# A change to a kernel

A Trainium2 kernel in raw Bass. Each change is traced through the code before it is run; then its result is given, and at the end why.

## The inputs

From the reference program:

~~~python
D_MODEL = 1024
BATCH = 1
SEQ = 256
DEPTH = 2
N_MIXERS = 2
N_RET = (DEPTH + 1) // 2
N_LRU = DEPTH // 2
RET_HEADS = D_MODEL // 256
RET_DK = 256
RET_DV = 2 * RET_DK
RET_QK_W = RET_HEADS * RET_DK
RET_V_W = RET_HEADS * RET_DV
RET_CHUNK = 128
ROPE_BASE = 10000.0
LRU_WIDTH = 1536
LRU_BLOCK = 256
LRU_BLOCKS = LRU_WIDTH // LRU_BLOCK
LRU_CONV = 4
LRU_C = 8.0
D_FF = ((8 * D_MODEL // 3 + 255) // 256) * 256
NORM_EPS = 1e-6
DEPTH_2 = 1
GRID_W = 64
CTX_LEN = 256
D_SSD = D_MODEL
SSD_HEADDIM = 64
SSD_HEADS = D_SSD // SSD_HEADDIM
SSD_GROUPS = 4
SSD_HEADS_PER_GROUP = SSD_HEADS // SSD_GROUPS
SSD_STATE = 128
CONV_W = 5
CHUNK = 128
CONV_DIM = D_SSD + 2 * SSD_GROUPS * SSD_STATE
D_FOURIER = D_MODEL // 2
FOURIER_GROUPS = 4
FOURIER_CH = D_FOURIER // FOURIER_GROUPS
D_MIX = D_SSD + D_FOURIER
D_PROJ = D_SSD + CONV_DIM + 2 * SSD_HEADS + D_FOURIER
N_EXPERT_GROUPS = 4
EXPERTS_PER_GROUP = 8
N_EXPERTS = N_EXPERT_GROUPS * EXPERTS_PER_GROUP
TOP_K_INNER = 2
def setup_inputs(seed=0):
    out = dict(first_inputs(seed))
    for name, value in second_inputs(seed + 1).items():
        if name != "x":
            out[name + "_2"] = value
    return out
def setup_inputs(seed=0):
    import zlib
    import numpy as np
    out = dict(_drawn_inputs(seed))
    spreads = {}
    factors = {'lru_gate_b': 14.461,
     'ctx_2': 4.232,
     'norm1_2': 2.885,
     'conv_b_2': 8.0,
     'd_skip_2': 200.0,
     'ssd_norm_2': 3.546,
     'b_rg_2': 21.957,
     'b_re_2': 18.345,
     'norm2_2': 3.251}
    for name, (base, spread) in spreads.items():
        noise = np.random.default_rng([zlib.crc32(name.encode()), seed]).standard_normal(out[name].shape)
        drawn = base * np.exp(spread * noise) if base else spread * noise
        out[name] = jnp.asarray(drawn.astype(out[name].dtype))
    for name, factor in factors.items():
        out[name] = (out[name] * factor).astype(out[name].dtype)
    return out
~~~

## The kernel

This version passes the check below. Parts that the changes do not touch are left out, as marked.

~~~python
from contextlib import ExitStack
import numpy as np
import concourse.bass as bass
from concourse import mybir
F32 = mybir.dt.float32
F32R = mybir.dt.float32r
I32 = mybir.dt.int32
ALU = mybir.AluOpType
ACT = mybir.ActivationFunctionType
AX_X = mybir.AxisListType.X
P = 128
T = 256
D = 1024
KD = D // P
# ... lines 15 to 18 left out
KL = LW // P
# ... lines 20 to 24 left out
KX, KB = D // P, SG_ * SN // P
# ... lines 26 to 40 left out
STAT, MODB = 6, 7
STRIP = 32
MODS = 12
_VEC = [("norm_g", 8 * KD), ("lconv_w", LCONV * KL), ("lconv_b", KL), ("lgate_b", 2 * KL), ("a_param", KL),
        ("b_mod", 6 * KD), ("norm1", KD), ("conv_w", CONV * 16), ("conv_b", 16), ("d_skip", KD), ("ssd_norm", KD),
        ("norm2", KD), ("final", KD), ("c", 2 * KD), ("b_route", NG + NE), ("dt_bias", 1), ("a_log", 1),
        ("eps", 1), ("desc", NJ), ("forward", 1), ("backward", 1), ("fold", 2)]
# ... lines 48 to 156 left out
def two_blocks(nc, a, out):
    ctx = ExitStack()
    with ctx:
# ... lines 160 to 165 left out
        def sem(name):
            return ctx.enter_context(nc.semaphore(name))
        ps = ctx.enter_context(nc.psum_tensor("ps", [P, 8, 512], F32))
# ... lines 169 to 171 left out
        ones = sb("ones", [P, P])
# ... lines 173 to 192 left out
        flat_cst = cst[:, :]
        lnb, rstd = lr2[:, 0, :], lr2[:, 1, :]
# ... lines 195 to 202 left out
        def col(name, i=0, n=1, rows=P):
            return vec[0:rows, VOFF[name][0] + i:VOFF[name][0] + i + n]
# ... lines 205 to 213 left out
        decay = at(1024, HEADS, 384, of=flat_cst)
# ... lines 215 to 219 left out
        sg_hi, sg_lo = over("work", 0, "sg_hi", KV, T), over("work", 8192, "sg_lo", KV, T)
        MIX0 = CHUNK_AT["mix_out"][0]
        def set_of(n):
            return (n - MIX0) % SPLIT if n >= MIX0 else n % SPLIT
        def part_hi(n):
            return w_hi[set_of(n)]
        def part_lo(n):
            return w_lo[set_of(n)]
        def set_free(n):
            return MIX0 if MIX0 <= n < MIX0 + SPLIT else n - SPLIT + 1
        sq2, scaled_up = at(6180, KD, T), at(13312, 2, T)
        upad, uc, gy, li = at(0, KL, LPAD + T), at(3108, KL, T), at(6180, KL, T), at(9256, KL, T)
        la = at(0, KL, T)
        lr_tail = at(12328, KL - KD, T)
        sp4, nsp4 = small[:, 96:96 + KL], small[:, 108:108 + KL]
        lsp = at(120, 3, KL, of=small)
        half_bias = small[:, 504:504 + 2 * KL]
        go_hi, go_lo = over("work", 0, "go_hi", KL, T), over("work", 9256, "go_lo", KL, T)
# ... lines 238 to 243 stand in the diff
        b_ctx = at(4608, KB, T)
        def xs_both(m):
            lo, hi = m % 4 * T, 1536 + m * T
            return at(lo, 2, hi - lo)[:, :, 0:T]
        xs_tok, b_tok = at(5632, 4, D), at(9728, 2, KB * P)
        mix = at(10752, KX + FG, T)
        h0 = at(0, SG_, 512, of=flat_sq)
        dtx, dtc = act2[0:ND, :, 0:T], lr2[0:ND, :, :]
        dta, dtb, scr = (x[0:ND] for x in (at(1024, 2, T), at(10752, 2, T), at(2048, 2, T, of=flat_cst)))
        wfour = act2[:, :, T:2 * T]
        spec = at(2048, 2, T, of=flat_cst)
        elog, sneg, stot = small[0:ND, 161:162], small[0:ND, 160:161], small[0:ND, 162:163]
        tok6 = at(256, 6, ND, of=small)
        xw = cut(ring[SLOT[DENSE - 1]][:, :], 4, D)
        decm = at(0, 4, 768, of=flat_hm)
        ce_at = [at(3072 + 512 * i, 512, of=flat_hm) for i in range(2)] + [at(512 * i, 512, of=flat_cst) for i in range(2)]
        xf, xb = xs_tok[:, 0:2, :], xs_tok[:, 2:4, :]
        cbx = at(0, 2, 2, 384)
        ysq = [at(9728, 512), at(10240, 512), at(2048, 512, of=flat_cst), at(0, 512, of=flat_sq)]
        ccs = cst[:, 0:256]
        clx, slx = at(256, 2, T, of=flat_cst), at(768, 2, T, of=flat_cst)
        smask = at(1280, 2, 384, of=flat_cst)
# ... lines 266 to 274 left out
        t_hi, t_lo = over("HM", KD * T, "t_hi", 2, D), over("work", 11600, "t_lo", 2, D)
        logits = at(288, 2, NG + NE)
        posP, gateP = at(7360, NE // 4 + 1, 8), at(7432, NE // 4 + 1, 8)
        msk, gw, pos1 = at(512, 2, NE), at(576, 2, NE), at(640, 2, NE)
        rt = at(704, 24, 64)
        S2, SGb, SGt = over("work", 2240, "S2", 2, 2, T), at(3264, 2, 2, T), over("work", 4288, "SGt", 2, T)
        xg = at(7504, 2, KD, T)
        gs, hs, hT = at(4800, FE), at(5312, FE), at(6848, KE, P)
        yp_hi, yp_lo = over("work", 5824, "yp_hi", D), over("HM", 0, "yp_lo", D)
        gcol = at(448, 2, 1, of=small)
        slot_full = [sem(f"slot_full{i}") for i in range(RING)]
        x_in = [sem(f"x_in{j}") for j in range(4)]
        first_in = [sem(f"first_in{j}") for j in range(4)]
        slot_used = [sem(f"slot_used{i}") for i in range(RING)]
        bank_full = [sem(f"bank_full{i}") for i in range(ROT)]
        bank_read = [sem(f"bank_read{i}") for i in range(ROT)]
        s = {n: sem(n) for n in (
            "ld_vec", "rtok_full", "rtok_ready", "g_ready", "gate_hi", "gate_lo",  "ld_glob", "ld_ret", "ld_ssd", "ld_ctx", "ld_wdt", "ld_wfour", "ld_route", "four_hi_ready", "y_hi_ready", "y_lo_ready", "dev_ready", "rtk_ready", "bias_ready",
# ... lines 293 to 299 stand in the diff
            "hs_ready", "ht_full", "ht_ready", "y_full", "yp_ready", "ylo_ready", "thi_ready", "gcol_ready", "out_done", "held_in", "dve_step", "act_step")}
        def bank(t):
            return ps[:, t % ROT, :]
        def await_room(pe, t):
            if t >= ROT:
                pe.wait_ge(bank_read[t % ROT], t // ROT)
        def await_full(eng, t):
            eng.wait_ge(bank_full[t % ROT], t // ROT + 1)
        def await_read(eng, t):
            eng.wait_ge(bank_read[t % ROT], t // ROT + 1)
        def chunks_by(name, j):
            first, count = CHUNK_AT[name]
            if name == "ret_v":
                return first + 4 * (j + 1) + 2
            if name == "ret_out" or name.startswith("ffn_out"):
                return min(first + -(-2 * (j + 1) * (KV if name == "ret_out" else KF) // BPC) + 2, CHUNK_AT["mix_out"][0])
            if name in OUTER and j < 4:
                return first + 10 + j // 2
# ... lines 318 to 342 left out
        def _(sp):
# ... lines 344 to 373 left out
            for n in range(RING):
                if EXPERT_SLOT[n] == PART_SLOT:
                    sp.wait_ge(s["h_ready"], KD)
                    first = 0
                    for x in (flat_cst, act2[:, :, :].rearrange("p a b -> p (a b)"), lr2[:, :, :].rearrange("p a b -> p (a b)")):
# ... lines 379 to 401 left out
        def _(pool):
            steps = [0]
            def settle(x):
                x.then_inc(s["pool_step"], 1)
                steps[0] += 1
                pool.wait_ge(s["pool_step"], steps[0])
            def sum_squares(i):
                for j in range(1, 4):
                    pool.wait_ge(s["sq_ready"], 4 * i + j + 1)
                    settle(pool.tensor_tensor(out=sq2[:, 0:2, :], in0=sq2[:, 0:2, :], in1=sq2[:, 2 * j:2 * j + 2, :],
                                              op=ALU.add))
                pool.tensor_tensor(out=sq2[:, 0, :], in0=sq2[:, 0, :], in1=sq2[:, 1, :], op=ALU.add).then_inc(
                    s["sum_ready"], 1)
            rstd2 = rstd[:, :].unsqueeze(1).to_broadcast([P, 2, T])
            sum_squares(0)
            await_unit(pool, 2)
            pool.dma_start(cst[:, :], a["ret_cst"]).then_inc(s["ld_ret"], 16)
            pool.dma_start(iota[:, :], a["glob"][:, 0:CAP]).then_inc(s["ld_glob"], 16)
            pool.dma_start(ident[:, :], a["glob"][:, CAP:CAP + P]).then_inc(s["ld_glob"], 16)
            pool.dma_start(upper[:, :], a["glob"][:, CAP + P:CAP + 2 * P]).then_inc(s["ld_glob"], 16)
# ... lines 422 to 438 stand in the diff
                pool.tensor_tensor(out=c2, in0=c2, in1=lnb.unsqueeze(1).to_broadcast([P, 2, T]), op=ALU.mult).then_inc(s["ctx_v"], 1)
            for j in range(4):
                pool.wait_ge(s["ctx_hi_ready"], 2 * j + 2)
                pool.tensor_tensor(out=ctx_lo[:, 2 * j:2 * j + 2, :], in0=cx[:, 2 * j:2 * j + 2, :],
                                   in1=ctx_hi[:, 2 * j:2 * j + 2, :].bitcast(F32), op=ALU.subtract).then_inc(s["ctx_lo_ready"], 1)
            sum_squares(4)
            pool.wait_ge(s["mod_full"], 12)
            pool.dma_start(wr[0], a["wroute"][:, 0:4, :]).then_inc(s["ld_route"], 16)
            pool.dma_start(wfour, a["wfour"].rearrange("p (a b) n -> p a (b n)", a=2)).then_inc(s["ld_wfour"], 16)
            await_full(pool, TILE["ssd_xs", KX - 1])
            pool.dma_start(cst[:, 0:2048], a["ssd_cst"]).then_inc(s["ld_ssd"], 16)
            pool.dma_start(wr[1], a["wroute"][:, 4:8, :]).then_inc(s["ld_route"], 16)
            await_full(pool, TILE["ssd_z", 3])
            for h in range(SH):
                await_read(pool, TILE["row", h])
                if h >= 4:
                    await_full(pool, TILE["y", h // 2 - 2])
                cg = c_lat[:, h // 4:h // 4 + 1, :].to_broadcast([P, 2, T])
                pool.tensor_tensor(out=cut(ce_at[h % 4], 2, T), in0=cut(act2[:, h % 2, :], 2, T), in1=cg, op=ALU.mult).then_inc(
                    s["ce_ready"], 1)
            for j in (1, 2):
                pool.wait_ge(s["sq_ready"], 4 * 6 + j + 1)
                settle(pool.tensor_tensor(out=SQ[:, 0:2, :], in0=SQ[:, 0:2, :], in1=SQ[:, 2 * j:2 * j + 2, :], op=ALU.add))
            pool.tensor_tensor(out=SQ[:, 0, :], in0=SQ[:, 0, :], in1=SQ[:, 1, :], op=ALU.add).then_inc(s["sum_ready"], 1)
        @block.tensor
        def _(pe):
# ... lines 465 to 471 left out
            def mm(o, l, r, start, stop, inc=None):
                i = pe.matmul(o, l, r, start=start, stop=stop)
                if left:
                    assert inc is None
                    i.then_inc(left.pop(), 1)
                elif inc is not None:
                    i.then_inc(inc, 1)
                return i
# ... lines 480 to 553 left out
            def mod_cols(i):
                await_read(pe, TILE["mod", i])
                for m in range(4):
                    n = 2 * (4 * i + m)
                    mm(ps[:, MODB, n:n + 2], act2[:, i % 2, m * P:(m + 1) * P], col("fold", 0, 2), True, True,
                       s["mod_full"] if m == 3 else None)
            def norm_sums(squares, bk=STAT):
                for j in range(4):
                    squares(j)
                    for c in (2 * j, 2 * j + 1):
                        mm(ps[:, bk, 0:T], ones[:, :], SQ[:, c, :], c == 0, c == KD - 1,
                           s["stats_full"] if c == KD - 1 else None)
            def squares_of_input(i):
                return lambda j: pe.wait_ge(s["sq_ready"], 4 * i + j + 1)
            def output_sums(i):
                pe.wait_ge(s["osum_ready"], i + 1)
                mm(ps[:, STAT, 0:T], ones[:, :], SQ[:, 0, :], True, False)
                pe.wait_ge(s["osq_ready"], 4 * i + 4)
                for c in (KD - 2, KD - 1):
                    mm(ps[:, STAT, 0:T], ones[:, :], SQ[:, c, :], False, c == KD - 1,
                       s["stats_full"] if c == KD - 1 else None)
            def next_input(i, name, units):
                if i:
                    chunk_end()
                    output_sums(i - 1)
                for u in units:
                    mod_rows(u)
                def after(c):
# ... lines 582 to 587 stand in the diff
                outer_gemm(name, i, after)
            def turned(t, srcs, last=True):
                for n, src in enumerate(srcs):
                    i = pe.transpose(bank(t)[:, n * P:(n + 1) * P], src, ident[:, :])
                i.then_inc(bank_full[t % ROT], 1)
            pe.wait_ge(s["ones_set"], 1)
            next_input(0, "ret_g", ())
            split_gemm("ret_g", KV, KD, in_hi, in_lo, tile="g", first_m=BPC)
            pe.wait_ge(s["rstd_ready"], 1)
            for tau in range(2):
                mm(ps[:, STAT, T + tau:T + tau + 1], rstd[:, tau * P:(tau + 1) * P], ones[:, 0:1], True, True,
                   s["rtok_full"] if tau == 1 else None)
            for h in range(HEADS):
                t = TILE["v", 2 * h]
                await_room(pe, t)
                await_room(pe, t + 1)
                for c in range(KD):
                    if c == 0:
# ... lines 606 to 629 left out
                t0, t1 = TILE[f"o{h}", 0], TILE[f"o{h}", 1]
                await_room(pe, t0)
                mm(bank(t0), sT[:, h % 2, 0:P], v[:, 0, h * DV:(h + 1) * DV], True, True, bank_full[t0 % ROT])
                await_room(pe, t1)
                mm(bank(t1), sT[:, h % 2, P:T], v[:, 0, h * DV:(h + 1) * DV], True, False)
                mm(bank(t1), sT[:, h % 2, T:T + P], v[:, 1, h * DV:(h + 1) * DV], False, True, bank_full[t1 % ROT])
            def turn_head(h):
                for tau in range(2):
                    t = TILE[f"t{h}", tau]
                    await_room(pe, t)
                    await_read(pe, TILE[f"o{h}", tau])
                    turned(t, [on[:, (2 * h + tau) % 4, c * P:(c + 1) * P] for c in range(4)])
            pe.wait_ge(s["ld_glob"], 48)
            for step, h in ((scores, 0), (scores, 1), (values, 0), (scores, 2), (values, 1), (turn_head, 0), (scores, 3),
                            (values, 2), (turn_head, 1), (values, 3), (mod_rows, 0), (turn_head, 2), (mod_cols, 0),
                            (turn_head, 3)):
                step(h)
            split_gemm("ret_out", KD, KV, sg_hi, sg_lo, lambda c: pe.wait_ge(s["gate_lo"], 2 * (c // 4 + 1)))
# ... lines 648 to 656 stand in the diff
            ffn(0)
            next_input(2, "lru_u", (3, 4))
            split_gemm("lru_u", KL, KD, in_hi, in_lo, first_m=BPC)
            split_gemm("lru_y", KL, KD, in_hi, in_lo)
            chunk_end()
            for n in range(KL // 2):
                if n % 3 == 0:
                    w = weights("lru_gate", n // 3)
                pe.wait_ge(s["uc_ready"], 2 * n + 2)
                for gate in range(2):
                    t = TILE["lru_gate", 2 * n + gate]
                    await_room(pe, t)
                    for m in range(2):
                        for c in range(2):
                            b = ((n % 3) * 2 + gate) * 4 + m * 2 + c
                            mm(bank(t)[:, m * T:(m + 1) * T], w[:, b * P:(b + 1) * P], uc[:, 2 * n + c, :], c == 0,
                               c == 1, bank_full[t % ROT] if m == 1 and c == 1 else None)
                if n == 2:
# ... lines 675 to 682 left out
            for n in range(3):
                w = weights("lru_out", n)
                if n == 0:
                    pe.wait_ge(s["g_done"], 1)
                else:
                    pe.wait_ge(s["go_ready"], n)
# ... lines 689 to 713 left out
            pe.wait_ge(s["ctx_lo_ready"], 4)
# ... lines 715 to 718 left out
            pe.wait_ge(s["sum_ready"], 5)
            mm(ps[:, STAT, 0:T], ones[:, :], sq2[:, 0, :], True, True, s["stats_full"])
# ... lines 721 to 746 left out
            def turn(m):
                pe.wait_ge(s["wt_ready"], KB // 2 + m + 1)
# ... lines 749 to 752 left out
            def turn_b(j):
                pe.wait_ge(s["wt_ready"], j + 1)
# ... lines 755 to 758 left out
            pe.wait_ge(s["wdt_lo_ready"], 1)
# ... lines 760 to 844 left out
            def y_sums(j):
                pe.wait_ge(s["sq_ready"], 4 * 5 + j + 1)
                for c in range(2):
                    mm(ps[:, STAT, 0:T], ones[:, :], ysq[j][:, c * T:(c + 1) * T], j == 0 and c == 0, j == 3 and c == 1,
                       s["stats_full"] if j == 3 and c == 1 else None)
            pe.wait_ge(s["wt_ready"], KX + 3 * KB // 2)
# ... lines 851 to 932 left out
            pe.wait_ge(s["sum_ready"], 6)
            pe.wait_ge(s["sq_ready"], 4 * 7)
            for tau in range(2):
                for n, c in enumerate((0, KD - 2, KD - 1)):
                    mm(ps[:, STAT, T + tau:T + tau + 1], SQ[:, c, tau * P:(tau + 1) * P], ones[:, 0:1], n == 0, n == 2,
# ... lines 938 to 947 left out
            mm(bank(t)[:, NE:2 * NE], ones[:, :], msk[:, 0, :], True, False)
            mm(bank(t)[:, NE:2 * NE], upper[:, :], msk[:, 1, :], False, True, bank_full[t % ROT])
            pe.wait_ge(s["dev_ready"], 1)
            mm(ps[:, STAT, T:T + NE], ones[:, :], msk[:, 0, :], True, False)
            mm(ps[:, STAT, T:T + NE], ones[:, :], msk[:, 1, :], False, True, s["count_full"])
# ... lines 953 to 956 left out
            def keep_busy(bk, n):
                for _ in range(2 * n):
                    pe.matmul(ps[:, bk, 0:P], ones[:, :], ones[:, :], start=True, stop=True)
            def scatter(use0, n0, par, end=False):
                for part in range(4):
# ... lines 962 to 968 left out
                    for m in range(2):
                        c = 2 * part + m
                        o = ps[:, 6 + (n0 + part) % 2, m * T:(m + 1) * T]
# ... lines 972 to 974 left out
            def gather(tp, half, first):
                for c in range(4 * half, 4 * half + 4):
                    o = ps[:, first + c % 4 // 2, c % 2 * T:(c % 2 + 1) * T]
# ... lines 978 to 993 left out
            with pe.Fori(0, n_rounds) as r:
                def four_pairs(b, begin):
                    turns = r * (EXPERT_UNITS // BODY) + b
                    for n in range(4):
# ... lines 998 to 1011 left out
                        for up in range(2):
# ... lines 1013 to 1016 left out
                            for c in range(KD):
# ... lines 1018 to 1026 left out
                                for e in range(2):
                                    lo = par * P + e * CAP
                                    mm(ps[e * CAP:(e + 1) * CAP, up, :], xg[:, tp, c, lo:lo + CAP],
# ... lines 1030 to 1034 left out
                        for tau in range(2):
                            i = pe.transpose(ps[:, 6 + (5 * n + 4) % 2, tau * P:(tau + 1) * P],
# ... lines 1037 to 1041 left out
                        for c in range(KE):
                            i = pe.transpose(ps[:, 0, c * P:(c + 1) * P], hs[:, c * P:(c + 1) * P], ident[:, :])
                        i.then_inc(s["ht_full"], 1)
                        pe.wait_ge(s["ht_ready"], pair + 1)
                        for c in range(KE):
# ... lines 1047 to 1050 left out
                            for half in range(2):
                                for e in range(2):
                                    lo = (2 * e + c % 2) * D + half * 512
                                    mm(ps[e * CAP:(e + 1) * CAP, 4 + half, :], hT[:, c, e * CAP:(e + 1) * CAP],
# ... lines 1055 to 1064 left out
        def _(act):
            steps = [0]
            def fn(o, i, f, inc=None, **kw):
                x = act.activation(o, i, f, **kw)
                if inc is not None:
                    x.then_inc(inc, 1)
                return x
            def settle(x):
                x.then_inc(s["act_step"], 1)
                steps[0] += 1
                act.wait_ge(s["act_step"], steps[0])
# ... lines 1076 to 1084 left out
            def inv_rms(n, bk=STAT):
# ... lines 1086 to 1088 left out
                settle(fn(lnb[:, :], ps[:, bk, 0:T], ACT.Ln, scale=1.0 / D, bias=col("eps")))
                fn(rstd[:, :], lnb[:, :], ACT.Exp, s["rstd_ready"], scale=-0.5)
# ... lines 1091 to 1093 left out
            def next_input(i, name, units):
# ... lines 1095 to 1098 left out
                for j in range(4):
                    for c in (2 * j, 2 * j + 1):
# ... lines 1101 to 1104 left out
                        fn(in_hi[:, c, :], X[:, c, :], ACT.Identity, s["in_hi_ready"], scale=col("norm_g", 2 * i * KD + c))
# ... lines 1106 to 1114 left out
            def mod_read(i):
                if i >= 2:
                    act.wait_ge(s["mod_full"], i - 1)
                read(TILE["mod", i], act2[:, i % 2, :])
            def mixer_out(name, before=None):
                for j in range(4):
# ... lines 1121 to 1123 left out
                    if j == 3:
                        fn(small[:, 500:501], col("eps"), ACT.Ln)
# ... lines 1126 to 1153 left out
            fn(small[:, 501:502], ones[:, 0:1], ACT.Identity)
# ... lines 1155 to 1157 left out
            fn(csil[:, :, 0:2], cut(col("c", 0, 2 * KD), KD, 2), ACT.Silu, s["csil_ready"])
# ... lines 1159 to 1162 left out
            for j in range(8):
                h, tau = divmod(j, 2)
                weights_hi(chunks_by("ret_v", h))
                if j == 0:
                    act.wait_ge(s["rtok_ready"], 1)
                    act.wait_ge(s["lsp_dve"], 1)
                    fn(lsp[:, 0, :], lsp[:, 0, :], ACT.Exp, s["lsp_act"], scale=-1.0)
                if j == 2:
                    act.wait_ge(s["lsp_dve"], 2)
                    fn(lsp[:, 2, :], lsp[:, 1, :], ACT.Ln, s["lsp_act"])
                read(TILE["v", j], v[:, tau, h * DV:(h + 1) * DV], ACT.Identity, scale=rtok[:, tau:tau + 1])
# ... lines 1174 to 1181 left out
                    fn(sg_hi[:, 4 * h:4 * h + 4, part], sg[:, 4 * h:4 * h + 4, part], ACT.Copy, s["gate_hi"])
            def deviation(h):
                for j in (2 * h, 2 * h + 1):
                    act.wait_ge(s["omv_ready"], j + 1)
                    fn(osd[:, j:j + 1], omv[:, j, 1:2], ACT.Sqrt, s["osd_ready"], bias=col("eps"))
            for step, h in ((deviation, 0), (deviation, 1), (gate_hi, 0), (deviation, 2), (gate_hi, 1), (deviation, 3),
                            (mod_read, 0), (gate_hi, 2), (gate_hi, 3)):
                step(h)
            mixer_out("ret_out", lambda j: weights_hi(chunks_by("ret_out", j)))
            next_input(1, "ffn_in0", (1, 2))
            def context_hi(j):
                act.wait_ge(s["ctx_v"], j + 1)
                act.wait_ge(s["coef_ready"], 1)
                for c in (2 * j, 2 * j + 1):
                    fn(cx[:, c, :], cx[:, c, :], ACT.Identity, s["ctx_w"], scale=coef[:, 0, c:c + 1], bias=mod[:, c, 1:2])
                act.wait_ge(s["ctx_w"], 2 * j + 2)
                for c in (2 * j, 2 * j + 1):
                    fn(ctx_hi[:, c, :], cx[:, c, :], ACT.Copy, s["ctx_hi_ready"])
# ... lines 1200 to 1208 stand in the diff
                    fn(act2[:, j % 2, :], act2[:, j % 2, :], ACT.Silu, s["silu_ready"])
                mixer_out(f"ffn_out{layer}", lambda j: weights_hi(chunks_by(f"ffn_out{layer}", j)))
            ffn(0)
            next_input(2, "lru_u", (3, 4))
            act.wait_ge(s["pads_zero"], 1)
            def first_tap(j):
                act.wait_ge(s["pool_ready"], j + 1)
                for i in (2 * j, 2 * j + 1):
                    fn(uc[:, i, :], upad[:, i, 0:T], ACT.Identity, s["tap_ready"], scale=col("lconv_w", i), bias=col("lconv_b", i))
            for j in range(KL // 2):
                t = TILE["lru_u", j]
                weights_hi(chunks_by("lru_u", j))
                await_full(act, t)
                fn(upad[:, 2 * j:2 * j + 2, LPAD:], cut(bank(t), 2, T), ACT.Copy, bank_read[t % ROT])
                if j:
                    first_tap(j - 1)
            def gelu(j):
                act.wait_ge(s["pool_ready"], KL // 2 + j + 1)
# ... lines 1227 to 1236 left out
            def gate_tiles(n):
                for gate in range(2):
                    t = TILE["lru_gate", 2 * n + gate]
                    await_full(act, t)
                    for m in range(2):
                        i = 2 * n + m
                        o = (r_tiles(i) if gate == 0 else li[:, i:i + 1, :]).rearrange("p a b -> p (a b)")
                        fn(o, bank(t)[:, m * T:(m + 1) * T], ACT.Tanh, bank_read[t % ROT] if m == 1 else None,
                           scale=0.5, bias=half_bias[:, gate * KL + i:gate * KL + i + 1])
            def decays(k):
                await_read(act, TILE["lru_gate", 4 * k])
                await_read(act, TILE["lru_gate", 4 * k + 2])
                for i in range(4 * k, 4 * k + 4):
                    fn(la[:, i, :], r_tiles(i)[:, 0, :], ACT.Exp, s["a_ready"] if i % 4 == 3 else None,
                       scale=nsp4[:, i:i + 1], bias=nsp4[:, i:i + 1])
                act.wait_ge(s["a_ready"], k + 1)
                for i in range(4 * k, 4 * k + 4):
                    fn(r_tiles(i)[:, 0, :], r_tiles(i)[:, 0, :], ACT.Tanh, s["th_ready"] if i % 4 == 3 else None,
                       scale=sp4[:, i:i + 1], bias=sp4[:, i:i + 1])
            def root(k):
                act.wait_ge(s["lsq_arg"], k + 1)
                u4 = uc[:, 4 * k:4 * k + 4, :].rearrange("p a b -> p (a b)")
                fn(u4, u4, ACT.Sqrt, s["lsq_ready"], scale=0.25)
            def third_hi(k):
                act.wait_ge(s["g_done"], k + 1)
                fn(go_hi[:, 4 * k:4 * k + 4, :], uc[:, 4 * k:4 * k + 4, :], ACT.Copy, s["go_hi_ready"])
            lo0 = CHUNK_AT["lru_out"][0]
            act.wait_ge(s["uc_ready"], KL)
            gate_tiles(0)
            gate_tiles(1)
            decays(0)
            gate_tiles(2)
            root(0)
            mod_read(5)
            gate_tiles(3)
            decays(1)
            gate_tiles(4)
            gate_tiles(5)
            mod_read(6)
            decays(2)
            mod_read(7)
            weights_hi(lo0 + 2)
            root(1)
            root(2)
            third_hi(1)
            weights_hi(lo0 + 3)
            third_hi(2)
# ... lines 1284 to 1289 stand in the diff
            act.wait_ge(s["ld_wdt"], 16)
            fn(wdt_hi[:, :, :], wdt[:, :, :], ACT.Copy, s["wdt_hi_ready"])
            mod_read(10)
            mod_read(11)
            s0 = CHUNK_AT["ctx_b"][0]
            def square_of(j):
                act.wait_ge(s["x_ready"], KD * 3 + 2 * j + 2)
                fn(pairs(sq2, j), pairs(X, j), ACT.Square, s["sq_ready"])
            def center(t, dsts, kinds):
                await_full(act, t)
                for n, (o, m) in enumerate(zip(dsts, kinds)):
                    fn(o, bank(t)[:, n * T:(n + 1) * T], ACT.Identity, s["center_ready"], scale=col("conv_w", CPAD * 16 + m),
                       bias=col("conv_b", m))
            def center_both(m):
                t = TILE["ssd_xs", m]
                await_full(act, t)
                fn(xs_both(m), cut(bank(t), 2, T), ACT.Identity, s["center_ready"], scale=col("conv_w", CPAD * 16 + m),
                   bias=col("conv_b", m))
            def center_two(name, v, j, first):
                center(TILE[name, j], [v[:, 2 * j + n, :] for n in range(2)], [first + 2 * j + n for n in range(2)])
            def silu_of(unit, v):
                await_read(act, unit)
                fn(v, v, ACT.Silu, s["wt_ready"])
# ... lines 1313 to 1328 left out
            for c in range(KD):
                act.wait_ge(s["scaled_ready"], c + 1)
                fn(SQ[:, c, :], SQ[:, c, :], ACT.Identity, s["x_mod"], scale=coef[:, 1, c:c + 1], bias=mod[:, c, 0:1])
                if c:
                    act.wait_ge(s["x_mod"], c)
# ... lines 1334 to 1336 left out
            act.wait_ge(s["x_mod"], KD)
# ... lines 1338 to 1341 left out
            for m in range(KX):
# ... lines 1343 to 1348 left out
                if m == 4:
                    act.wait_ge(s["dt_dve"], 1)
                    fn(dtb, dtb, ACT.Exp, s["dt_act"], scale=-1.0)
                    fn(elog, col("a_log", rows=ND), ACT.Exp, s["dt_act"])
                if m == 5:
                    act.wait_ge(s["dt_dve"], 2)
                    fn(dta, dtc, ACT.Ln, s["dt_act"])
# ... lines 1356 to 1384 left out
            fn(dtc[:, 0, :], dtc[:, 0, :], ACT.Exp, s["dt_act"])
# ... lines 1386 to 1422 left out
            for h in range(SH):
# ... lines 1424 to 1432 left out
                if h % 2 == 0:
                    for j in range(2):
                        mid = T - j * P
                        fn(dm[:, j * 384:j * 384 + mid], bank(t)[:, j * P:T], ACT.Relu, scale=-1.0, bias=tok6[:, j, h:h + 1])
                        fn(dm[:, j * 384 + mid:(j + 1) * 384], bank(t)[:, T:T + (j + 1) * P], ACT.Relu,
                           s["rl_ready"] if j else None, scale=-1.0, bias=tok6[:, j, SH + h:SH + h + 1])
# ... lines 1439 to 1442 left out
                fn(act2[:, h % 2, :], bank(t), ACT.Exp, bank_read[t % ROT])
                if h % 2 == 0:
                    act.wait_ge(s["rl_ready"], h // 2 + 1)
                fn(dm, dm, ACT.Exp, s["dec_ready"], scale=-1.0 if h % 2 == 0 else 1.0)
# ... lines 1447 to 1451 left out
            fn(dev_tok, vec[:, 0:2], ACT.Sqrt)
# ... lines 1453 to 1463 left out
            fn(dev_tok, ps[:, STAT, T:T + 2], ACT.Sqrt, s["dev_ready"], scale=1.0 / D, bias=col("eps"))
            def token_rows(j):
# ... lines 1466 to 1470 left out
                fn(t_hi[:, tau, half * 512:(half + 1) * 512], bank(t), ACT.Copy, s["thi_ready"], scale=rstd_tok[:, tau:tau + 1])
# ... lines 1472 to 1474 left out
            fn(rt[:, 1, 0:8], rt[:, 0, 0:8], ACT.Exp, s["exp_ready"])
# ... lines 1476 to 1478 left out
            fn(rt[:, 14, 0:2], rt[:, 13, 0:2], ACT.Exp, s["exp_ready"])
            def gathered(tp, half, first, count):
                for n in range(2):
                    act.wait_ge(s["gath_full"], count + (n + 1))
                    for m in range(2):
                        c = 4 * half + 2 * n + m
                        fn(xg[:, tp, c, :], ps[:, first + n, m * T:(m + 1) * T], ACT.Identity, s["xg_ready"],
                           scale=coef[:, 2, c:c + 1], bias=mod[:, 3 * KD + c, 0:1])
# ... lines 1487 to 1490 left out
            with act.Fori(0, n_rounds) as r:
                with act.Fori(0, EXPERT_UNITS // BODY) as b:
                    turns = r * (EXPERT_UNITS // BODY) + b
                    for n in range(4):
                        pair, tp, par = turns * 4 + n, n // 2, n % 2
                        act.wait_ge(s["gu_full"], pair * 2 + 1)
                        fn(gs, ps[:, 0, :], ACT.Silu, s["gs_ready"])
                        act.wait_ge(s["ht_full"], pair + 1)
                        fn(hT[:, :, :].rearrange("p a b -> p (a b)"), ps[:, 0, :], ACT.Copy, s["ht_ready"])
# ... lines 1500 to 1502 left out
                        for half in range(2):
                            fn(yp_hi[:, half * 512:(half + 1) * 512], ps[:, 4 + half, :], ACT.Copy, s["yp_ready"],
                               scale=gcol[:, par, :])
# ... lines 1506 to 1508 left out
        def _(dve):
            steps = [0]
            def settle(x):
                x.then_inc(s["dve_step"], 1)
                steps[0] += 1
                dve.wait_ge(s["dve_step"], steps[0])
# ... lines 1515 to 1529 left out
            MUL, ADD, SUB, MAX, EQ = ALU.mult, ALU.add, ALU.subtract, ALU.max, ALU.is_equal
            def log1p_begin(w, o):
                settle(ts(w, w, 1.0, SUB))
                settle(stt(o, w, 0.0, w, EQ, ADD))
                settle(dve.reciprocal(o, o))
# ... lines 1535 to 1548 left out
            def normed(n, src, dst, gain=None):
                dve.wait_ge(s["rstd_ready"], n + 1)
# ... lines 1551 to 1573 left out
            def next_input(i, name):
                first = CHUNK_AT[name][0]
                dve.wait_ge(s["rstd_ready"], 2 * i)
# ... lines 1577 to 1596 left out
                tt(sq2[:, 0, :], sq2[:, 0, :], sq2[:, 1, :], ADD, s["sum_ready"])
                weights_lo(first + KD)
            def gain_of(i):
                return lambda c: col("norm_g", i * KD + c)
            dve.memset(ones[:, :], 1.0).then_inc(s["ones_set"], 1)
# ... lines 1602 to 1610 left out
            ap = col("a_param", 0, KL)
            stt(lsp[:, 0, :], ap, -1.0, ap, MUL, MAX, s["lsp_dve"])
            for j in range(8):
                t = TILE["g", j]
                weights_lo(chunks_by("ret_g", j))
                dve.wait_ge(s["rstd_ready"], 1)
# ... lines 1617 to 1619 left out
            ts(rtok, ps[:, STAT, T:T + 2], 1.0 / P, MUL, inc=s["rtok_ready"])
# ... lines 1621 to 1629 left out
            ts(half_bias, col("lgate_b", 0, 2 * KL), 0.5, MUL)
# ... lines 1631 to 1652 left out
            def head_norm(h):
# ... lines 1654 to 1658 left out
                for tau in range(2):
                    j, t = 2 * h + tau, TILE[f"o{h}", tau]
                    dve.wait_ge(s["osd_ready"], j + 1)
                    settle(dve.reciprocal(ors[:, j:j + 1], osd[:, j:j + 1]))
# ... lines 1663 to 1678 left out
                            (decayed, 3), (head_norm, 2), (gate_lo, 0), (gated, 1), (head_norm, 3), (gate_lo, 1), (gated, 2),
                            (gate_lo, 2), (gated, 3), (gate_lo, 3)):
                step(h)
            output_squares(0, lambda j: weights_lo(chunks_by("ret_out", j)))
            weights_lo(chunks_by("ret_out", 3))
            next_input(1, "ffn_in0")
            def modulated(lo, hi):
                bm = col("b_mod", lo, hi - lo).unsqueeze(2).to_broadcast([P, hi - lo, 2])
                return tt(mod[:, lo:hi, :], ps[:, MODB, 2 * lo:2 * hi].rearrange("p (a b) -> p a b", b=2), bm, ADD)
            def modulation():
                settle(modulated(0, 5 * KD))
                for n, (part, which, gain) in enumerate(((4, 0, "norm2"), (1, 0, "norm1"), (1, 1, "norm1"))):
                    stt(coef[:, 2 - n, :], mod[:, part * KD:(part + 1) * KD, which], 1.0, col(gain, 0, KD), ADD, MUL,
                        s["coef_ready"] if n == 2 else None)
            def ffn(layer):
                for j in range(KF // 2):
                    tg, tu = TILE[f"ffn_in{layer}", 2 * j], TILE[f"ffn_in{layer}", 2 * j + 1]
                    hid, hi = cut(act2[:, j % 2, :], 2, T), hid_hi[:, 2 * j:2 * j + 2, :]
# ... lines 1697 to 1705 stand in the diff
                    await_full(dve, tg)
                    tt(hid, cut(bank(tg), 2, T), rstd2, MUL, bank_read[tg % ROT])
                    weights_lo(chunks_by(f"ffn_in{layer}", 2 * j + 1))
                    await_full(dve, tu)
                    tt(scaled_up, cut(bank(tu), 2, T), rstd2, MUL, bank_read[tu % ROT])
                    await_read(dve, tu)
                    dve.wait_ge(s["silu_ready"], KF // 2 * layer + j + 1)
                    settle(tt(hid, hid, scaled_up, MUL))
                    settle(dve.tensor_copy(hi, hid))
                    tt(hid_lo[:, 2 * j:2 * j + 2, :], hid, hi.bitcast(F32), SUB, s["hid_ready"])
# ... lines 1716 to 1721 stand in the diff
            for i in range(KL):
                weights_lo(first + min(count, 10 + (5 * i + 4) // 4))
                dve.wait_ge(s["tap_ready"], i + 1)
                wk = [col("lconv_w", kk * KL + i) for kk in range(LCONV)]
                for kk in range(1, LCONV):
                    x = stt(uc[:, i, :], upad[:, i, kk:kk + T], wk[kk], uc[:, i, :], MUL, ADD,
                            s["uc_ready"] if kk == LCONV - 1 else None)
                    if kk < LCONV - 1:
                        settle(x)
            def four(v, n):
                return v[:, 4 * n:4 * n + 4, :]
            def arguments(k):
                await_read(dve, TILE["lru_gate", 4 * k + 1])
                await_read(dve, TILE["lru_gate", 4 * k + 3])
                settle(stt(four(li, k), four(li, k), 1.0, four(uc, k), ADD, MUL))
                dve.wait_ge(s["a_ready"], k + 1)
                settle(tt(four(uc, k), four(la, k), four(la, k), MUL))
                dve.wait_ge(s["th_ready"], k + 1)
                stt(four(uc, k), four(uc, k), 1.0, r_tiles(4 * k, 4), ADD, MUL, s["lsq_arg"])
            def scans(k):
                dve.wait_ge(s["lsq_ready"], k + 1)
# ... lines 1743 to 1748 left out
                tt(four(uc, k), four(uc, k), four(gy, k), MUL, s["g_done"])
            def third_lo(k):
                dve.wait_ge(s["go_hi_ready"], k)
                tt(go_lo[:, 4 * k:4 * k + 4, :], four(uc, k), go_hi[:, 4 * k:4 * k + 4, :].bitcast(F32), SUB, s["go_ready"])
# ... lines 1753 to 1769 left out
            dve.wait_ge(s["rstd_ready"], 8)
            s0 = CHUNK_AT["ctx_b"][0]
            def taps(t, dsts, srcs, kinds):
                order = [kk for kk in range(CONV) if kk != CPAD]
                for kk in order:
                    d = kk - CPAD
                    lo, hi = max(0, -d), T - max(0, d)
                    for n, (o, x, m) in enumerate(zip(dsts, srcs, kinds)):
                        o2 = o[..., lo:hi]
                        last = kk == order[-1] and n == len(dsts) - 1
                        i = stt(o2, x[..., lo + d:hi + d], col("conv_w", kk * 16 + m), o2, MUL, ADD,
# ... lines 1781 to 1784 left out
            def taps_both(m):
                centers[0] += 1
                dve.wait_ge(s["center_ready"], centers[0])
                t = TILE["ssd_xs", m]
                taps(t, [xs_both(m)], [cut(bank(t), 2, T)], [m])
            def taps_two(name, v, j, first):
                centers[0] += 2
                dve.wait_ge(s["center_ready"], centers[0])
# ... lines 1793 to 1802 left out
            dve.wait_ge(s["wdt_hi_ready"], 1)
            tt(wdt_lo[:, :, :], wdt[:, :, :], wdt_hi[:, :, :].bitcast(F32), SUB, s["wdt_lo_ready"])
            taps_two("ctx_b", b_ctx, 0, KX)
            weights_lo(s0 + 5)
            dve.wait_ge(s["mod_full"], 12)
# ... lines 1808 to 1817 left out
            for m in range(KX):
                taps_both(m)
                weights_lo(s0 + 8 + m)
                if m == 1:
                    await_full(dve, t_dt)
                    ts(dtx, cut(bank(t_dt)[0:ND, :], 2, T), col("dt_bias", rows=ND), ADD, inc=bank_read[t_dt % ROT])
# ... lines 1824 to 1845 left out
            for half in range(2):
# ... lines 1847 to 1852 left out
                settle(ts(dst, fw, col("forward", rows=ND), MUL))
                settle(stt(dst, bw, col("backward", rows=ND), dst, MUL, ADD))
# ... lines 1855 to 1874 left out
            tt(shift_bias, bank(t)[:, 0:NG + NE], col("b_route", 0, NG + NE), ADD, bank_read[t % ROT])
# ... lines 1876 to 1889 left out
            def y_out(pair):
# ... lines 1891 to 1893 left out
                stt(yx, yx, col("d_skip", pair), bank(t)[:, 0:T], MUL, ADD, bank_read[t % ROT])
# ... lines 1895 to 1943 left out
            dve.wait_ge(s["rstd_ready"], 10)
            for c in range(KX):
                stt(xs_lat[:, c, :], xs_lat[:, c, :], col("ssd_norm", c), rstd[:, :], MUL, MUL, s["h_ready"])
# ... lines 1947 to 1962 left out
            dve.reciprocal(rstd_tok, dev_tok).then_inc(s["rtk_ready"], 1)
# ... lines 1964 to 1972 left out
            def first_max(o, x, top, tmp, n):
                settle(reduce(top, x, MAX))
                settle(tt(o, x, wide(top, n), EQ))
                settle(tt(o, o, col("desc", NJ - n, n).unsqueeze(1).to_broadcast([P, 2, n]), MUL))
# ... lines 1977 to 2024 left out
            def scatter_add(use0, n0, end=False):
                for part in range(4):
                    dve.wait_ge(s["sc_full"], use0 + (n0 + part + 1))
                    for m in range(2):
                        c = 2 * part + m
                        stt(X[:, c, :], ps[:, 6 + (n0 + part) % 2, m * T:(m + 1) * T], mod[:, 5 * KD + c, 0:1], X[:, c, :], MUL,
# ... lines 2031 to 2046 left out
            settle(dve.reciprocal(r2(17), r2(12)))
# ... lines 2048 to 2056 left out
            settle(reduce(rt[:, 22, 0:1], ps[:, STAT, T:T + NE], MAX))
# ... lines 2058 to 2076 left out
            with dve.Fori(0, n_rounds) as r:
                with dve.Fori(0, EXPERT_UNITS // BODY) as b:
                    turns = r * (EXPERT_UNITS // BODY) + b
                    for n in range(4):
# ... lines 2081 to 2086 left out
                        tt(hs, gs, ps[:, 1, :], MUL, s["hs_ready"])
                        dve.wait_ge(s["sc_full"], turns * 20 + (5 * n + 5))
                        weighted = ps[:, 6 + (5 * n + 4) % 2, 0:T]
                        dve.tensor_reduce(gcol[:, par, :], weighted, AX_X, ADD).then_inc(s["gcol_ready"], 1)
                        ts(SGt[:, par, :], weighted, 0.0, ALU.is_gt, inc=s["sc_free"])
                        for half in range(2):
                            part = slice(half * 512, (half + 1) * 512)
                            dve.wait_ge(s["yp_ready"], pair * 2 + (2 + half))
                            stt(yp_lo[:, part], ps[:, 4 + half, :], gcol[:, par, :], yp_hi[:, part].bitcast(F32), MUL, SUB,
# ... lines 2096 to 2101 left out
            normed(10, lambda c: X[:, c, :], lambda c: H[:, c, :], lambda c: col("final", c))
# ... lines 2103 to 2133 left out
def _constants():
# ... lines 2135 to 2159 left out
    glob = np.concatenate([np.tile(np.arange(CAP, dtype=f), (P, 1)), np.eye(P, dtype=f),
                           np.triu(np.ones((P, P), f), 1)], 1)
    return ret, ssd, glob
def _layout(i):
# ... lines 2164 to 2174 left out
    z0, x0 = 0, D
    b0 = x0 + D
# ... lines 2177 to 2179 left out
    parts = {
        "mod": np.concatenate([_units(_rows(one["w_mod_2"][0][:, i * 512:(i + 1) * 512]).reshape(P, -1)) for i in range(MODS)]),
        "ret_q": _blocks(wr[:, 0:D]), "ret_k": _blocks(wr[:, D:lo]), "ret_g": _outer_blocks(wr[:, lo + hv:]),
# ... lines 2183 to 2189 left out
    for layer in range(2):
        parts[f"ffn_in{layer}"] = _outer_blocks(one["ffn_w_in"][layer], ffn_order)
        parts[f"ffn_out{layer}"] = _blocks(one["ffn_w_out"][layer])
# ... lines 2193 to 2219 left out
    put("eps", np.float32(EPS))
    put("desc", np.arange(NJ, 0, -1, dtype=np.float32))
    put("forward", np.ones((SH, 1), np.float32), SH)
# ... lines 2223 to 2225 left out
    wroute = np.concatenate([one["w_rg_2"][0], one["w_re_2"][0].transpose(1, 0, 2).reshape(D, NE)], 1)
# ... lines 2227 to 2231 left out
def kernel(**inputs):
# ... lines 2233 to 2240 left out
    return np.ascontiguousarray(y.transpose(2, 1, 0)).reshape(1, T, D)
~~~

## The check

Each version is built for the chip and then run in the instruction-level simulator with its race detector on. The run must end, and the outputs must be finite and agree with the reference within bounds. A version can fail by a data race, a semaphore race, a deadlock, NaN or inf, wrong values, a read of memory that it has not written, or a refusal by the build. The simulator fills memory that was never written with NaN and refuses most reads of bytes that still belong to an earlier tile.

## Change 1, to the kernel above

~~~diff
--- before.py
+++ after.py
@@ -238,6 +238,7 @@
         def r_tiles(i, n=1):
             return M[:, i:i + n, :] if i < KD else lr_tail[:, i - KD:i - KD + n, :]
         sqc, cx = at(11264, KD, T), at(0, KD, T, of=flat_cst)
+        ctx_sq = flat_cst[:, 2048:2048 + T]
         ctx_hi, ctx_lo = over("work", 11264, "ctx_hi", KD, T), over("cst", 0, "ctx_lo", KD, T)
         wdt_hi, wdt_lo = over("work", 1024, "wdt_hi", KD, ND), over("work", 1280, "wdt_lo", KD, ND)
         xs_lat, b_lat, c_lat = at(1536, KX, T), at(3584, KB, T), at(4608, KB, T)
@@ -293,7 +294,7 @@
             "ones_set", "csil_zero", "csil_ready", "w_hi_ready", "w_lo_ready", "chunk_used", "in_hi_ready", "in_lo_ready",
             "sq_ready", "osq_ready", "osum_ready", "sum_ready", "silu_ready", "hid_ready", "gy_ready", "pool_ready", "pool_step", "stats_full", "rstd_ready", "scaled_ready", "h_ready", "x_ready", "rope_done",
             "on_ready", "omv_ready", "osd_ready", "pads_zero", "uc_ready", "tap_ready", "lsp_dve", "lsp_act", "a_ready",
-            "th_ready", "lsq_arg", "lsq_ready", "g_done", "go_hi_ready", "go_ready", "mod_full", "wt_ready", "ctx_sum", "ctx_full", "ctx_dev", "ctx_rstd", "ctx_v", "ctx_w", "ctx_hi_ready", "ctx_lo_ready", "coef_ready", "wdt_hi_ready", "wdt_lo_ready", "center_ready", "x_mod",
+            "th_ready", "lsq_arg", "lsq_ready", "g_done", "go_hi_ready", "go_ready", "mod_full", "wt_ready", "ctx_sum", "ctx_full", "ctx_rstd", "ctx_v", "ctx_w", "ctx_hi_ready", "ctx_lo_ready", "coef_ready", "wdt_hi_ready", "wdt_lo_ready", "center_ready", "x_mod",
             "dt_dve", "dt_act", "dt_ready", "xw_ready", "xd_ready", "rl_ready", "cl_ready", "ce_ready", "dec_ready",
             "m_ready", "y_ready", "exp_arg", "exp_ready", "msk_ready", "count_full", "route_ready", "moe_init",
             "eq_ready", "sel_ready", "gath_full", "xg_ready", "sc_full", "sc_free", "gu_full", "gs_ready",
@@ -422,17 +423,16 @@
             pool.dma_start(wdt[:, :, :], a["wdt"]).then_inc(s["ld_wdt"], 16)
             pool.wait_ge(s["sum_ready"], 2)
             pool.dma_start(cx, a["ctx"]).then_inc(s["ld_ctx"], 16)
+            pool.wait_ge(s["ld_ctx"], 16)
+            settle(pool.tensor_tensor(out=sqc, in0=cx, in1=cx, op=ALU.mult))
+            settle(pool.tensor_tensor(out=sqc[:, 0:4, :], in0=sqc[:, 0:4, :], in1=sqc[:, 4:8, :], op=ALU.add))
+            settle(pool.tensor_tensor(out=sqc[:, 0:2, :], in0=sqc[:, 0:2, :], in1=sqc[:, 2:4, :], op=ALU.add))
+            pool.tensor_tensor(out=ctx_sq, in0=sqc[:, 0, :], in1=sqc[:, 1, :], op=ALU.add).then_inc(s["ctx_sum"], 1)
             pool.wait_ge(s["rstd_ready"], 5)
             for j in range(KL):
                 await_read(pool, TILE["lru_u", j] if j < KL // 2 else TILE["lru_y", j - KL // 2])
                 v = upad[:, 2 * j:2 * j + 2, LPAD:] if j < KL // 2 else gy[:, 2 * j - KL:2 * j - KL + 2, :]
                 pool.tensor_tensor(out=v, in0=v, in1=rstd2, op=ALU.mult).then_inc(s["pool_ready"], 1)
-            pool.wait_ge(s["sum_ready"], 4)
-            pool.wait_ge(s["ld_ctx"], 16)
-            settle(pool.tensor_tensor(out=sqc, in0=cx, in1=cx, op=ALU.mult))
-            settle(pool.tensor_tensor(out=sqc[:, 0:4, :], in0=sqc[:, 0:4, :], in1=sqc[:, 4:8, :], op=ALU.add))
-            settle(pool.tensor_tensor(out=sqc[:, 0:2, :], in0=sqc[:, 0:2, :], in1=sqc[:, 2:4, :], op=ALU.add))
-            pool.tensor_tensor(out=sqc[:, 0, :], in0=sqc[:, 0, :], in1=sqc[:, 1, :], op=ALU.add).then_inc(s["ctx_sum"], 1)
             pool.wait_ge(s["ctx_rstd"], 1)
             for j in range(4):
                 c2 = cx[:, 2 * j:2 * j + 2, :]
@@ -582,6 +582,9 @@
                     if c == (5 if i else 4):
                         pe.wait_ge(s["sum_ready"], i + 1)
                         mm(ps[:, STAT, 0:T], ones[:, :], sq2[:, 0, :], True, True, s["stats_full"])
+                        if i == 3:
+                            pe.wait_ge(s["ctx_sum"], 1)
+                            mm(ps[:, STAT, T:2 * T], ones[:, :], ctx_sq, True, True, s["ctx_full"])
                     if c == 6:
                         for u in units:
                             mod_cols(u)
@@ -648,9 +651,6 @@
             next_input(1, "ffn_in0", (1, 2))
             def ffn(layer):
                 split_gemm(f"ffn_in{layer}", 14, KD, in_hi, in_lo, first_m=BPC)
-                if layer:
-                    pe.wait_ge(s["ctx_sum"], 1)
-                    mm(ps[:, STAT, T:2 * T], ones[:, :], sqc[:, 0, :], True, True, s["ctx_full"])
                 split_gemm(f"ffn_in{layer}", 2 * KF, KD, in_hi, in_lo, first_m=14)
                 split_gemm(f"ffn_out{layer}", KD, KF, hid_hi, hid_lo,
                            lambda c: pe.wait_ge(s["hid_ready"], KF // 2 * layer + c // 2 + 1))
@@ -1200,9 +1200,6 @@
             def ffn(layer):
                 for j in range(KF // 2):
                     weights_hi(chunks_by(f"ffn_in{layer}", 2 * j))
-                    if layer and j == 4:
-                        act.wait_ge(s["ctx_full"], 1)
-                        fn(lnb, ps[:, STAT, T:2 * T], ACT.Sqrt, s["ctx_dev"], scale=1.0 / D, bias=col("eps"))
                     if layer and 6 <= j < 10:
                         context_hi(j - 6)
                     await_read(act, TILE[f"ffn_in{layer}", 2 * j])
@@ -1284,6 +1281,10 @@
             weights_hi(lo0 + 6)
             mixer_out("lru_out", lambda j: weights_hi(lo0 + 7 + j))
             next_input(3, "ffn_in1", (8, 9))
+            act.wait_ge(s["rstd_ready"], 7)
+            act.wait_ge(s["ctx_full"], 1)
+            settle(fn(lnb, ps[:, STAT, T:2 * T], ACT.Ln, scale=1.0 / D, bias=col("eps")))
+            fn(lnb, lnb, ACT.Exp, s["ctx_rstd"], scale=-0.5)
             ffn(1)
             inv_rms(7)
             mixer_last(OUTPUTS[3])
@@ -1697,9 +1698,6 @@
                     weights_lo(chunks_by(f"ffn_in{layer}", 2 * j))
                     if layer and j == 2:
                         modulation()
-                    if layer and j == 5:
-                        dve.wait_ge(s["ctx_dev"], 1)
-                        dve.reciprocal(lnb, lnb).then_inc(s["ctx_rstd"], 1)
                     if j == 0:
                         dve.wait_ge(s["mod_full"], 3 if layer == 0 else 10)
                         dve.wait_ge(s["rstd_ready"], 4 * layer + 3)
@@ -1716,6 +1714,7 @@
                 output_squares(1 + 2 * layer, lambda j: weights_lo(chunks_by(f"ffn_out{layer}", j)))
                 weights_lo(chunks_by(f"ffn_out{layer}", 3))
             ffn(0)
+            dve.wait_ge(s["ctx_sum"], 1)
             next_input(2, "lru_u")
             dve.memset(upad[:, :, 0:LPAD], 0.0).then_inc(s["pads_zero"], 1)
             first, count = CHUNK_AT["lru_u"][0], CHUNK_AT["lru_u"][1] + CHUNK_AT["lru_y"][1]
~~~

### Trace

1. The hunks in order.
 - Names: `ctx_sq = flat_cst[:, 2048:2048 + T]` is added, one [128, 256] F32 slice of `cst`.
 - Semaphores: `ctx_dev` is dropped from the list.
 - Pool: the four square/add instructions on `sqc` move ahead of `pool.wait_ge(s["rstd_ready"], 5)`. The last one now writes `ctx_sq`, and the wait on `sum_ready` 4 goes.
 - PE `next_input`: for i == 3, at c == 5, a wait on `ctx_sum` and a matmul into `ps[:, STAT, T:2 * T]` are added, incrementing `ctx_full`. The same matmul leaves `ffn(1)`.
 - ACT: the Sqrt in `ffn` goes. After `next_input(3, ...)` come waits on `rstd_ready` 7 and `ctx_full` 1, then Ln and Exp on `lnb`, incrementing `ctx_rstd`.
 - DVE: the reciprocal of `lnb` and its wait go, and `dve.wait_ge(s["ctx_sum"], 1)` is added before `next_input(2, "lru_u")`.

2. Space and first writer of `ctx_sq`. `cst` already carries `decay` at columns 1024 to 2560 (4 x 384) and `ysq[2]` at 2048 to 2560, so 2048 to 2304 is in bounds. `cx` is columns 0 to 2048 and does not overlap. The fourth Pool instruction writes all 256 columns, and PE reads them after `ctx_sum` 1. Could `decay` for head 2 (1792 to 2176) or head 3 (2176 to 2560) still be read? Its DVE use comes before DVE's `next_input(1)`, whose `sum_ready` increment Pool awaits at 2. The context DMA already overwrites part of head 2 behind that same wait. Later users `scr`, `spec` and `ysq` belong to the SSD stage, after this PE matmul. This closes.

3. `sqc` written early. It is work columns 11264 to 13312. The retention stage has `sg_lo` at 8192 to 12288, so its last four chunks overlap. Are they still being read? `sum_ready` reaches 2 only in DVE `next_input(1)`, which first waits for `rstd_ready` 2. That comes from ACT after `output_sums(0)`, and PE issues `output_sums(0)` behind the whole `ret_out` gemm. The Trainium skill's TensorE page says matmuls start and complete in program order, so `sg_lo` is finished with.

4. `sqc` during `ffn(0)`. `scaled_up` starts at 13312, exactly where `sqc` ends, and `sq2` is 6180 to 8228. The lines placing `hid_hi` and `hid_lo` are left out. In layer 1, however, `context_hi` writes `ctx_hi` at the same 11264 to 13312 while the hidden tiles are live, which fixes those columns as outside them. The allocation is thus compatible with layer 0 too.

5. `sqc` against the LRU stage. `li` (9256 to 12328) and `lr_tail` (12328 to 13352) overlap it. DVE now waits for `ctx_sum` 1 before `next_input(2)`, so its later `uc_ready` increments carry Pool's completion to ACT, which waits on `uc_ready` KL before `gate_tiles(0)`. The four Pool instructions are chained by `settle`, and the fourth signals on completion. Closed by the new DVE wait.

6. Removed `sum_ready` 4 wait. It kept old `sqc` writes behind the LRU reads; those writes have moved. `ctx_hi` is now written by ACT after `ctx_v`, which follows `ctx_rstd`, which follows `rstd_ready` 7. DVE and PE have left `li` and `go_lo` by that point.

7. Deadlock check. Pool needs `sum_ready` 2 and `ld_ctx` 16 for `ctx_sum`. Neither depends on DVE's new wait, which stands after `ffn(0)`. PE's new wait at i == 3 is met long before. ACT's wait for `ctx_full` is met by the PE instruction directly behind the `stats_full` matmul. There is no cycle.

8. `lnb`. `rstd_ready` counts run 1; 2, 3; 4, 5; 6, 7 for inputs 0 to 3, agreeing with DVE's `4 * layer + 3` = 7 and with `inv_rms(7)` next. ACT waits for 7, so the Exp that reads `lnb` has finished before the new Ln overwrites it. The Ln is settled before Exp. Pool's reads of `lnb` end at `ctx_v` 4, and `context_hi(3)` waits for that before `inv_rms(7)`. The value is exp(-0.5 ln(mean + eps)), the reciprocal root as before. The F32 operands of Ln and Exp in SBUF and PSUM are legal for ACT.

9. The new PE matmul and its neighbours. At i = 3, c = 5, PE issues
 `mm(ps[:, STAT, 0:T], ones[:, :], sq2[:, 0, :], True, True, s["stats_full"])`
 then `pe.wait_ge(s["ctx_sum"], 1)`
 then `mm(ps[:, STAT, T:2 * T], ones[:, :], ctx_sq, True, True, s["ctx_full"])`.
 Both write bank 6, all four quadrants: bytes 0 to 1023 and 1024 to 2047 of one 2 KiB bank. On `stats_full`, ACT runs `inv_rms`: `fn(lnb[:, :], ps[:, bk, 0:T], ACT.Ln, ...)` with bk = STAT. Does anything hold the second matmul until that read ends? The only wait between is `ctx_sum` 1, met since the first feed-forward. `rstd_ready` 7 is waited on by ACT and DVE, not by PE here. The second matmul therefore writes bank 6 while ACT may read it.

10. Do disjoint columns excuse it? The Trainium skill's PSUM page says collisions are judged per bank and 32-partition quadrant, not by address: a TensorE write beside a ScalarE read raises an error even at disjoint columns, and the guard must be by bank. Cleared has-written bits do no harm to the finished sum, but the simultaneous access remains.

11. How the earlier placement was ordered. It followed `split_gemm(..., 14, ...)`, seven two-chunk tiles on the rotating banks 0 to 5. The seventh must await `bank_read` of the first, which DVE gives only after `rstd_ready` 7, so the ACT read was over. The rtok matmuls into the same bank likewise follow `pe.wait_ge(s["rstd_ready"], 1)`, and the count matmuls follow `dev_ready`. At the new place c == 5 belongs to the outer gemm of `ffn_in1`, and no such wait stands between the two matmuls.

12. Weighing. Moved buffers, `lnb`, semaphore counts and progress all close. What remains is the pair on bank 6: the ACT Ln of `inv_rms(6)` against the PE context matmul. It is unordered on every schedule, and likely to overlap since the matmul is issued immediately behind the one that wakes ACT. The values would probably be right if only bytes counted. The forecast is a PSUM bank conflict reported as a data race.

Verdict before the run: it fails with a data race (chance of passing: 21 in 100).

### Result

The version failed with a data race.

~~~text
PsumBankConflict: PSUM bank conflict (core 0): Activation READ(ps) and the earlier PE WRITE(ps) both use PSUM bank 6, partitions 0-31, and nothing orders them: the earlier instruction is PE instruction #4108 and engine Activation is only synchronized with PE instructions through #4107.
Prior Instruction I-5175 :  PE Matmult wait:S[ctx_sum]>=1 out=[dt.float32@ps_set+3328:[[4096, 128], [1, 256]]] in=[dt.float32@cst_set+2048:[[2560, 128], [1, 256]], dt.float32@ones_set:[[128, 128], [1, 128]]] start_tensor_calc=True stop_tensor_calc=True tile_size=(128, 128) tile_position=(0, 0)  update:S[ctx_full]++1
Current Instruction I-10803 : ACT Activation wait:S[x_ready]>=24 out=[dt.float32@lr2_set:[[512, 128], [1, 256]]] in=[dt.float32@ps_set+3072:[[4096, 128], [1, 256]], dt.float32@vec_set+398:[[411, 128], [1, 1]], 0.0009765625, 0] func=ActivationFunctionType.Ln  update:S[act_step]++1
~~~

## Trying a fix

Steps 9 and 10 found this. PE #4108 is the `ctx_full` matmul at `ps_set+3328`; ACT's Ln reads `ps_set+3072`, both bank 6, and ACT is ordered only through #4107. The repair tried here puts both writes before `stats_full`, still after `inv_rms(5)`; the `sum_ready` wait supplies the latter.

~~~diff
--- before.py
+++ after.py
@@ -582,8 +582,8 @@
                     if c == (5 if i else 4):
                         pe.wait_ge(s["sum_ready"], i + 1)
-                        mm(ps[:, STAT, 0:T], ones[:, :], sq2[:, 0, :], True, True, s["stats_full"])
                         if i == 3:
                             pe.wait_ge(s["ctx_sum"], 1)
                             mm(ps[:, STAT, T:2 * T], ones[:, :], ctx_sq, True, True, s["ctx_full"])
+                        mm(ps[:, STAT, 0:T], ones[:, :], sq2[:, 0, :], True, True, s["stats_full"])
                     if c == 6:
                         for u in units:
~~~

PE completes the context matmul before the one that raises `stats_full`, so neither ACT read can meet it. The earlier read by `inv_rms(5)` ended before `rstd_ready` 6, which DVE awaits before its `sum_ready` increment. The second start flag clears bits, not the finished context sums. No count or wait is added. The main risk is a second fault hidden so far, in the left-out placement of the hidden tiles or in the earlier Pool writes. Chance of passing: 83 in 100.

The patched version passed the check.

The pass bears out that, with the context matmul first, the `stats_full` wait of ACT covers both writes to the bank. It cures the fault; the patched version was not run on a chip. All of change 1 stays. The statistics matmul now stands behind `ctx_sum` and the context matmul. A PE wait for `rstd_ready` 7 between the two matmuls would also order them, but its progress rests on left-out lines.

## Why change 1 failed

The Trainium skill's PSUM page decides the case: two engines are kept apart by bank and quadrant, not by address. Before the change, as step 11 infers from lines that are partly left out, the `bank_read` waits inside the first `split_gemm` of `ffn(1)` held the context matmul until ACT's read was over.

A chip is exposed too: that page gives an overlapping TensorE write and ScalarE read as `PSUM_COLLISION`, status 1004, mostly with wrong read data. Whether these two overlap in time was not run.

The trace in hindsight. The forecast was right, and by the right cause. Step 9 decided it by asking what holds the second matmul until the Ln has read; step 10 supplied the per-bank rule.

Step 11 is loose in one count: `split_gemm(f"ffn_in{layer}", 14, ..., first_m=BPC)` starts at chunk `BPC`, so its seven two-chunk tiles include those that `outer_gemm` likely issued first. Step 11 also rests partly on left-out values of `ROT` and `BPC` and on the unseen body of `split_gemm`. Step 4 infers the hidden tiles' place from layer 1.

The patched version keeps the moved `sqc` and `ctx_sq` writes, the new DVE wait and the new Ln and Exp, so the closings of steps 2 to 8 are compatible with its pass in the simulator.

To carry over. When a matmul is moved next to one whose semaphore releases another engine's read, check whether both write the same PSUM bank and quadrants. Disjoint columns do not order them; the reader's wait must cover the later write, or that write must wait for the read.
